# A change to a kernel

A Trainium2 kernel in raw Bass. Each change is traced through the code before it is run; then its result is given, and at the end why.

## The inputs

From the reference program:

~~~python
D_MODEL = 1024
BATCH = 1
SEQ = 512
DEPTH = 2
GRID_W = 64
CTX_LEN = 256
EPS = 1e-6
A_HEADS = 4
A_QK_DIM = 64
A_V_DIM = 2 * A_QK_DIM
B_HEADS = 8
B_HEAD_DIM = 64
A_Q_W = A_HEADS * 2 * A_QK_DIM
A_V_W = A_HEADS * A_V_DIM
B_W = B_HEADS * B_HEAD_DIM
ATTN_SPLITS = [A_Q_W, 2 * A_Q_W, 2 * A_Q_W + A_V_W, 2 * A_Q_W + A_V_W + B_W, 2 * A_Q_W + A_V_W + 2 * B_W]
ATTN_IN_W = 2 * A_Q_W + A_V_W + 3 * B_W
ATTN_OUT_W = A_V_W + B_W
Q_BLOCK = 128
NA_ROWS = 8
NA_COLS = 16
ROPE_BASE = 10000.0
CHUNK = 128
C_GROUPS = 8
C_WIDTH = D_MODEL
C_GROUP_W = C_WIDTH // C_GROUPS
PEER_HEADS = 8
N_KEYS = 128
N_EXPERTS = N_KEYS * N_KEYS
PEER_KEY_DIM = 256
PEER_HALF = PEER_KEY_DIM // 2
PEER_TOPK = 16
PEER_BLOCK = 128
N_ATTN_LAYERS = (DEPTH + 1) // 2
N_CHUNK_LAYERS = DEPTH // 2
kernel_name = "hybrid_diffattn_natten_chunkgmlp_peer_prefix"
_drawn_inputs = setup_inputs
def setup_inputs(seed: int = 0) -> dict:
    key = jax.random.key(seed)
    ks = jax.random.split(key, 26)
    D = D_MODEL
    La, Lc = N_ATTN_LAYERS, N_CHUNK_LAYERS
    def nrm(k, shape, s):
        return jax.random.normal(k, shape, jnp.float32) * s
    return {
        "x": nrm(ks[0], (BATCH, SEQ, D), 1.0),
        "c": nrm(ks[1], (BATCH, D), 1.0),
        "ctx": nrm(ks[2], (BATCH, CTX_LEN, D), 1.0),
        "c_ctx": nrm(ks[3], (D,), 1.0),
        "w_mod": nrm(ks[4], (DEPTH, D, 6 * D), D ** -0.5),
        "b_mod": nrm(ks[5], (DEPTH, 6 * D), 0.02),
        "attn_w_in": nrm(ks[6], (La, D, ATTN_IN_W), D ** -0.5),
        "attn_w_out": nrm(ks[7], (La, ATTN_OUT_W, D), ATTN_OUT_W ** -0.5),
        "lambda_q1": nrm(ks[8], (La, A_QK_DIM), 0.1),
        "lambda_k1": nrm(ks[9], (La, A_QK_DIM), 0.1),
        "lambda_q2": nrm(ks[10], (La, A_QK_DIM), 0.1),
        "lambda_k2": nrm(ks[11], (La, A_QK_DIM), 0.1),
        "subln_g": 1.0 + nrm(ks[12], (La, A_V_DIM), 0.05),
        "na_rpb": nrm(ks[13], (La, B_HEADS, 2 * NA_ROWS - 1, 2 * NA_COLS - 1), 0.5),
        "chunk_w_in": nrm(ks[14], (Lc, D, 2 * C_WIDTH), D ** -0.5),
        "chunk_b_in": nrm(ks[15], (Lc, 2 * C_WIDTH), 0.02),
        "chunk_ln_g": 1.0 + nrm(ks[16], (Lc, C_WIDTH), 0.05),
        "chunk_ln_b": nrm(ks[17], (Lc, C_WIDTH), 0.02),
        "chunk_w_s": nrm(ks[18], (Lc, C_GROUPS, CHUNK, CHUNK), CHUNK ** -0.5),
        "chunk_b_s": 1.0 + nrm(ks[19], (Lc, C_GROUPS, CHUNK), 0.05),
        "chunk_w_out": nrm(ks[20], (Lc, C_WIDTH, D), C_WIDTH ** -0.5),
        "peer_w_query": nrm(ks[21], (DEPTH, D, PEER_HEADS * PEER_KEY_DIM), D ** -0.5),
        "peer_sub_keys": nrm(ks[22], (DEPTH, PEER_HEADS, 2, N_KEYS, PEER_HALF), PEER_HALF ** -0.5),
        "peer_u": nrm(ks[23], (DEPTH, N_EXPERTS, D), D ** -0.5),
        "peer_v": nrm(ks[24], (DEPTH, N_EXPERTS, D), PEER_HEADS ** -0.5),
        "final_norm_g": 1.0 + nrm(ks[25], (D,), 0.05),
    }
def setup_inputs(seed=0):
    import zlib
    import numpy as np
    out = dict(_drawn_inputs(seed))
    spreads = {}
    factors = {'lambda_k1': 5.891, 'lambda_q2': 6.397, 'chunk_b_in': 3.39, 'chunk_ln_b': 4.607}
    for name, (base, spread) in spreads.items():
        noise = np.random.default_rng([zlib.crc32(name.encode()), seed]).standard_normal(out[name].shape)
        drawn = base * np.exp(spread * noise) if base else spread * noise
        out[name] = jnp.asarray(drawn.astype(out[name].dtype))
    for name, factor in factors.items():
        out[name] = (out[name] * factor).astype(out[name].dtype)
    return out
~~~

## The kernel

This version passes the check below. Parts that the changes do not touch are left out, as marked.

~~~python
import math
from contextlib import ExitStack
import numpy as np
import concourse.bass as bass
from concourse import mybir
F32 = mybir.dt.float32
F32R = mybir.dt.float32r
BF16 = mybir.dt.bfloat16
F16 = mybir.dt.float16
U32 = mybir.dt.uint32
ACT = mybir.ActivationFunctionType
ALU = mybir.AluOpType
AX = mybir.AxisListType.X
P = 128
D = 1024
KT = D // P
T = 512
TT = T // P
TC = 256
TK = T + TC
KK = TK // P
CW = 512
# ... lines 23 to 25 left out
HA, HB, DH = 4, 8, 64
QK_SCALE = DH ** -0.5
LAM_INIT = 0.8 - 0.6 * math.exp(-0.3 * 0)
EPS = 1e-6
PH, NKEY, TOPK = 8, 128, 16
HP = 2 * PH
NE = NKEY * NKEY
DEPTH = 2
NEG = -3.0e38
# ... lines 35 to 37 left out
NT = NE // P
NG = NKEY // 2
TD = T - P
ROUTE = (1, 2, 3, 0)
REST_AT = 13
# ... lines 43 to 54 stand in the diff
NVROW = 4
NVRAW = 5
FULL, SHORT = 4, 4
NCAND = FULL * TOPK + (TOPK - FULL) * SHORT
BASE = 17408
def at_least(eng, sem, value):
    if isinstance(value, int) and value <= 0:
        return
    eng.wait_ge(sem, value)
class Chain:
    def __init__(self, eng, sem, start=0):
        self.eng, self.sem, self.n = eng, sem, start
# ... lines 67 to 70 left out
def backbone(nc, a, out):
    with ExitStack() as ctx:
        def sb(name, kib, shape, dt=F32):
            return nc.alloc_sbuf_tensor_at(name, shape, dt, offset=BASE + int(kib * 1024))
        def sem(name):
            return ctx.enter_context(nc.semaphore(name))
# ... lines 77 to 79 left out
        ident = sb("ident", 17.25, [P, P])
        iota = sb("iota", 17.75, [P, P])
# ... lines 82 to 89 left out
        iota8 = sb("iota8", 22.75, [P, NKEY // TOPK])
        carrier = sb("carrier", 22.6875, [P, 1])
        iota16 = sb("iota16", 22.125, [P, TOPK])
# ... lines 93 to 161 left out
        qhi_first = [[sb(f"qhi{layer}_{n}", at, [P, KT, P], F32R) for n, at in enumerate(places)]
                     for layer, places in enumerate(((112, 116, 96), (112, 116, 104)))]
        qhi_ring = [sb(f"qhi{n}", at, [P, KT, P], F32R) for n, at in enumerate((96, 100, 104, 28, 32, 36))]
        rdiag = sb("rdiag", 108, [P, TT, P])
        vrow = [sb(f"vrow{n}", at, [P, D]) for n, at in enumerate((60, 64, 68, 182))]
        acc = sb("acc", 74, [P, D])
        eidx = sb("eidx", 187.5, [P, NPK], U32)
        aidx = sb("aidx", 188, [P, NPK], U32)
# ... lines 170 to 176 stand in the diff
        ohi = sb("ohi", 56, [P, KT, T], F32R)
        olo = sb("olo", 24, [P, KT, T], F32R)
# ... lines 179 to 181 left out
        ylo = sb("ylo", 88, [P, KT, T], F32R)
        mixhi = [[sb(f"mixhi{part}_{n}", at, [P, CW], F32R) for n, at in enumerate(places)]
# ... lines 184 to 189 stand in the diff
        topi = sb("topi", 181, [P, PH, 2, TOPK], U32)
        candv = sb("candv", 182, [P, PH, TOPK])
        candi = sb("candi", 182.5, [P, PH, TOPK], U32)
        shifted = sb("shifted", 183, [P, 2, PH, TOPK], U32)
        rank = sb("rank", 184, [P, 2, PH, TOPK])
        zsum = sb("zsum", 185, [P, 2, PH])
        key1 = sb("key1", 185.5, [P, PH, TOPK])
        pick = [sb(f"pick{r}", 187.5 + 2 * r, [P, 4, PH, TOPK]) for r in range(TT)]
        Vraw = [sb(f"Vraw{n}", at, [P, D]) for n, at in enumerate((108, 112, 84, 196, 200))]
        Vhi = [sb(f"Vhi{n}", at, [P, D], F32R) for n, at in enumerate((116, 120, 88))]
        Vlo = [sb(f"Vlo{n}", at, [P, D], F32R) for n, at in enumerate((124, 128, 92))]
        act = [sb(f"act{n}", at, [P, TD]) for n, at in enumerate((132, 80, 82, 72))]
        Gin = [sb(f"Gin{n}", at, [P, TD]) for n, at in enumerate((186, 204, 96, 97.5))]
# ... lines 203 to 209 stand in the diff
        ps = ctx.enter_context(nc.psum_tensor("ps", [P, 8, T], F32))
        def scores_of(u):
            b = 3 * (u % 2)
            return ps[:, b:b + 3, :].rearrange("p b n -> p (b n)").rearrange("p (m k) -> p m k", m=2)
        turned = ps[:, 6, :]
        o_bank = ps[:, 7, 0:P]
        osums = ps[:, 7, P:P + HA * TT]
# ... lines 217 to 228 left out
        slot_of, landed_by, before = [], [], []
        taken = [[] for _ in range(RING + 1)]
        for n, (kind, layer, c) in enumerate(chunks):
# ... lines 232 to 239 left out
        IN_BANKS = 6
# ... lines 241 to 250 left out
        def columns(c, f, x, xl):
            lo = ring_lo[slot_of[W_IN + c]]
            cols = slice(f * P, (f + 1) * P)
# ... lines 254 to 257 left out
        def tokens(c, x, xl, tt):
            lo = ring_lo[slot_of[W_IN + c]]
            cols = slice(tt * P, (tt + 1) * P)
# ... lines 261 to 264 left out
        for c, (name, dst) in enumerate((("rope", qaT), ("rope", kaT), ("v", va), ("copy", qbT), ("copy", kbT),
                                         ("v", vb))):
            if name == "v":
                for tt in range(KK):
                    x, xl, at = (xinhi, xinlo, tt) if tt < TT else (xchi, xclo, tt - TT)
# ... lines 270 to 356 left out
        pick_ready = sem("pick_ready")
        bias_used = sem("bias_used")
        bank_shared = sem("bank_shared")
        H_step = sem("H_step")
# ... lines 361 to 366 stand in the diff
        vrow_in = [sem(f"vrow_in{n}") for n in range(NVROW)]
        acc_done = sem("acc_done")
# ... lines 369 to 385 left out
        G_in = [sem(f"G_in{n}") for n in range(4)]
# ... lines 387 to 461 left out
        def query_bank(n):
            return ps[:, (2, 3, 1, 0)[n] if n < 4 else 2 + n % 2, :]
        R_BANK = 6
        def pair_of(m):
# ... lines 466 to 471 stand in the diff
            return 0 if m < SUM_AT else min(NPK, ((m - SUM_AT + 1) * NPK + NT - SUM_AT - 4) // (NT - SUM_AT - 3))
        n_mixer = [KT, 2 * KT]
        n_peer = [KT, 2 * KT]
        def chunk_used(n):
            kind, layer, c = chunks[n]
            if kind == "attn_in":
# ... lines 478 to 487 left out
        def _(sp):
# ... lines 489 to 491 left out
            sp.dma_start(ident[:, :], a["ident"]).then_inc(consts_in, 16)
            def load_chunk(n):
                if before[n] is not None:
                    sp.wait_ge(*chunk_used(before[n]))
                kind, layer, c = chunks[n]
# ... lines 497 to 522 left out
            for dst, name in ((cosT, "cosT"), (sinT, "sinT"), (rot, "rot"), (lamin, "lam"), (sublg, "subln_g"),
                              (iota, "iota"), (iota16, "iota16"), (iota8, "iota8"),
                              (fing, "final_g"), (bu, "bu"), (mask, "mask"), (ones_row, "ones_row")):
                sp.dma_start(dst[tuple(slice(None) for _ in dst.shape)], a[name]).then_inc(tab_in, 16)
            events = [(KT * (c - 1), 1, c) for c in range(2, NIN)]
            events += [(PART_AT[mbefore[m]], 0, m) for m in range(SOON, PARTS * NCH)]
            for _, what, n in sorted(events):
                (load_chunk if what else load_mod_part)(n)
# ... lines 531 to 539 stand in the diff
                else:
                    sp.wait_ge(bias_used, h - 1)
                sp.dma_start(btab[h % 2][:, :, :, :], a["btab"][2 * h:2 * h + 2].rearrange("h p s k -> p h s k")
                             ).then_inc(bias_in[h % 2], 16)
                if h == 1:
                    sp.wait_ge(zeros_ready, 1)
                    for n in range(NZERO):
# ... lines 547 to 553 left out
            def load_V(layer, m):
# ... lines 555 to 562 left out
                else:
                    sp.wait_ge(pick_ready, (layer + 1) * TT)
                sp.dma_start(Vraw[m % NVRAW][:, :], a["V"][layer, m // 2, m % 2]).then_inc(V_in[m % NVRAW], 16)
            def load_act(layer, m):
                if m >= 4:
                    sp.wait_ge(H_ready, layer * NT + m - 3)
                elif m == 0:
                    sp.wait_ge(pick_ready, (layer + 1) * TT)
# ... lines 571 to 573 left out
                sp.dma_start(act[m % 4][:, :], act_dram[layer][m, :, P:T]).then_inc(act_in[m % 4], 16)
            def load_gates(layer, m):
                if m >= 4:
# ... lines 577 to 583 stand in the diff
                        sp.wait_ge(up_mm, layer * NT + 2 * (pair - 2))
                    sp.dma_start(Uraw[pair % 3][:, :, :], a["UT"][layer, pair]).then_inc(U_in[pair % 3], 16)
                for pair in range(3):
                    load_U(pair)
                for m in range(NT):
                    if m % 2 == 0 and 2 <= m < NT - 4:
# ... lines 590 to 601 stand in the diff
                    load_act(layer, m)
                load_gates(layer, 2)
# ... lines 604 to 633 left out
        def _(act_e):
# ... lines 635 to 676 left out
            def row_to_sbuf(n):
                act_e.wait_ge(row_mm, n + 1)
                nc.scalar.copy(modrow[:, n, :], ps[0:2, n, :]).then_inc(row_out, 1)
# ... lines 680 to 716 left out
            def probsT_out(u, n):
# ... lines 718 to 721 left out
                nc.scalar.copy(ATbuf[u % 2][:, b0 * P:b1 * P], turned[:, 0:(b1 - b0) * P]).then_inc(probsT_ready, 1)
# ... lines 723 to 764 left out
            def split_query(layer, n):
                w = W_Q[layer] + n // 4
                slot, cols = query_tile(layer, n)
# ... lines 768 to 773 left out
                nc.scalar.copy(qhi_of(layer, n)[:, :, :], ring[slot][:, :, cols]).then_inc(U_hi, 1)
# ... lines 775 to 777 left out
            def peer_route(layer):
# ... lines 779 to 783 left out
                def split_U(m):
                    slot, cols = pair_of(m)
# ... lines 786 to 791 left out
                    nc.scalar.copy(Uhi[(HP + m) % 3][:, :, :], Uraw[slot][:, :, cols]).then_inc(U_hi, 1)
# ... lines 793 to 805 left out
                def gelu(m):
                    i = layer * NT + m
# ... lines 808 to 813 stand in the diff
                for m in range(NT):
                    if 1 <= m < NT - 2:
# ... lines 816 to 818 left out
                        store_act(m - 1)
                    if m in EXP_AT:
# ... lines 821 to 826 stand in the diff
                        split_V(layer, 1)
                store_act(NT - 1)
# ... lines 829 to 876 left out
        def _(pe):
            def chunk_landed(n):
                pe.wait_ge(w_in[slot_of[n]], landed_by[n])
            def modulation(i):
# ... lines 881 to 883 left out
                for j in range(4):
                    col = (4 * i + j) * 2
                    mm = nc.tensor.matmul(ps[:, 7, col:col + 1], macc[:, i % 2, j * P:(j + 1) * P],
                                          ones[:, 0:1], start=True, stop=True)
                mm.then_inc(mod_mm, 1)
            def modulation_rows(n):
# ... lines 890 to 896 left out
                mm.then_inc(row_mm, 1)
            def modulation_columns(n):
# ... lines 899 to 903 left out
                mm.then_inc(mod_mm, 1)
# ... lines 905 to 1037 left out
            def mix_products(g, ready, count, tile, sem, bias=None, after=None):
                for k in range(KT):
                    pe.wait_ge(mix_split, g * KT + k + 1)
                    pe.wait_ge(ready, count + k + 1)
                    for j in range(4):
# ... lines 1043 to 1046 left out
                        if k == KT - 1:
                            if bias is not None:
                                mm = bias(g, bank)
                            mm.then_inc(sem, 1)
                    if k < KT - 1:
                        mm.then_inc(mix_used, 1)
                    if after is not None:
                        after(k)
            def weights_still(hi, lo):
                def tile(g, k, j):
                    cols = slice(j * P, j * P + P)
# ... lines 1058 to 1067 left out
            def v_bias(g, bank):
                cols = slice((g - 2) * CW, (g - 1) * CW)
# ... lines 1070 to 1072 left out
            def peer_route(layer):
                def key_scores(n):
# ... lines 1075 to 1077 left out
                    for r in range(TT):
                        mm = nc.tensor.matmul(ps[:, 4 + n % 2, r * P:(r + 1) * P], qT[n % 2][:, r * P:(r + 1) * P],
                                              keysT[:, n, :], start=True, stop=True)
                    mm.then_inc(score_done, 1)
                def query(n, k):
                    slot, cols = query_tile(layer, n)
                    hi, lo = qhi_of(layer, n)[:, k, :], ring_lo[slot][:, k, cols]
                    for j, (w, x) in enumerate(((hi, xhi), (hi, xlo), (lo, xhi))):
                        mm = nc.tensor.matmul(query_bank(n), w, x[:, k, :],
# ... lines 1087 to 1089 left out
                for k in range(KT):
                    pe.wait_ge(x_split, 2 * layer * KT + k + 1)
                    for n in range(NQ1):
                        mm = query(n, k)
                        if k == KT - 1:
                            mm.then_inc(q_mm, 1)
                pe.wait_ge(keys_in, 16 * (layer + 1))
                for n in range(NQ1, HP):
# ... lines 1098 to 1101 left out
                    for k in range(KT):
                        mm = query(n, k)
                    mm.then_inc(q_mm, 1)
# ... lines 1105 to 1107 left out
                def up(m):
# ... lines 1109 to 1113 left out
                    at_least(pe, act_done, i - 1)
                    slot, cols = pair_of(m)
                    for k in range(KT):
                        hi, lo = Uhi[(HP + m) % 3][:, k, :], Ulo[slot][:, k, cols]
                        for j, (w, x) in enumerate(((hi, xhi), (hi, xlo), (lo, xhi))):
# ... lines 1119 to 1127 stand in the diff
                    pe.wait_ge(H_ready, i + 1)
                    for d in range(KT):
                        if m == 0 and d == 6:
                            pe.wait_ge(act_done, (layer + 1) * NT)
                        cols = slice(d * P, (d + 1) * P)
                        for j, (w, x) in enumerate(((Vhi, Hhi), (Vhi, Hlo), (Vlo, Hhi))):
                            mm = nc.tensor.matmul(down_bank(d)[:, P:T], w[m % 3][:, cols], x[m % 3][:, :],
                                                  start=(m == 0 and j == 0), stop=(m == NT - 1 and j == 2))
                        if m == NT - 1:
                            if d == 0:
                                pe.wait_ge(acc_done, (layer + 1) * NPK)
                            mm = nc.tensor.transpose(down_bank(d)[:, 0:P], acc[:, cols], ident[:, :])
                            mm.then_inc(dn_last, 1)
                    if m < NT - 1:
                        mm.then_inc(dn_mm, 1)
# ... lines 1143 to 1164 left out
            for g in range(KT):
                at_least(pe, y_ready, g - 1)
                for tt in range(TT):
                    mm = nc.tensor.matmul(ps[:, 4 + g % 2, tt * P:(tt + 1) * P], vsb[:, tt, g * P:(g + 1) * P],
                                          wsT[:, g, :], start=True, stop=True)
                mm.then_inc(sv_mm, 1)
# ... lines 1171 to 1178 left out
        def _(pool):
            def mix_rest(i0, i1):
                for i in range(i0, i1):
                    pool.wait_ge(mix_hi, i + 1)
                    n = mix_slot(i)
                    nc.gpsimd.tensor_tensor(ring_lo[n][:, mix_row(i), :], ring[n][:, mix_row(i), :],
                                            mixhi_of(i)[:, :].bitcast(F32), ALU.subtract).then_inc(mix_split, 1)
# ... lines 1186 to 1189 left out
            def peer_rests(layer):
                pair(2 * layer + 2, 0)
                for n in range(HP):
# ... lines 1193 to 1196 left out
                    slot, cols = query_tile(layer, n)
# ... lines 1198 to 1200 left out
                for m in range(REST_AT):
                    pool.wait_ge(U_hi, layer * NW + HP + m + 1)
                    slot, cols = pair_of(m)
                    nc.gpsimd.tensor_tensor(Ulo[slot][:, :, cols], Uraw[slot][:, :, cols],
                                            Uhi[(HP + m) % 3][:, :, :].bitcast(F32),
                                            ALU.subtract).then_inc(U_split, 1)
            def put_gates(layer):
# ... lines 1208 to 1213 stand in the diff
                    for k in range(TOPK):
                        nc.gpsimd.indirect_dma_start(
                            G_dram[layer].rearrange("m p (t o) -> (m p t) o", o=1),
                            bass.IndirectOffsetOnAxis(ap=gidx[r][:, h * TOPK + k:h * TOPK + k + 1], axis=0),
                            pick[r][:, 3, h, k:k + 1], None, compute_op=ALU.add).then_inc(G_put[r], 16)
            def peer_rows(layer):
                def gather_act(p):
                    nc.gpsimd.indirect_dma_start(
                        picked[:, :, :].rearrange("p h k -> p (h k)")[:, p:p + 1], None,
                        act_dram[layer].rearrange("m p (t o) -> (m p t) o", o=1),
                        bass.IndirectOffsetOnAxis(ap=aidx[:, p:p + 1], axis=0)).then_inc(picked_in[p // TOPK], 16)
# ... lines 1225 to 1247 left out
            for k in range(KT):
                pool.wait_ge(y_hi, k + 1)
                nc.gpsimd.tensor_tensor(ylo[:, k, :], yT[:, k, :], yhi[:, k, :].bitcast(F32),
                                        ALU.subtract).then_inc(y_split, 1)
# ... lines 1252 to 1256 left out
        def _(dve):
# ... lines 1258 to 1275 left out
            def stats(n):
                width, inv = NORMS[n][1], RINV[n]
                if n >= 2:
                    dve.wait_ge(sq_summed, (n - 1) * len(SUMMED))
                    nc.vector.tensor_scalar(roots[:, 0, :], ps[:, NORM_BANK[n], 0:TT], EPS, 1.0 / (D * D),
                                            ALU.add, ALU.mult).then_inc(ms_ready, 1)
# ... lines 1282 to 1306 left out
            def scaled(n):
# ... lines 1308 to 1315 left out
                for k in range(KT):
                    scale = fing[:, k:k + 1] if sc is None else mods[:, layer, sc + k, who:who + 1]
                    nc.vector.scalar_tensor_tensor(out=dst[:, k, :], in0=src[:, k, :], scalar=scale,
                                                   in1=inv, op0=ALU.mult, op1=ALU.mult).then_inc(x_scaled, 1)
# ... lines 1320 to 1323 left out
            def sum_part(m):
# ... lines 1325 to 1331 left out
                for k in range(rows):
# ... lines 1333 to 1335 left out
                    else:
                        ins = nc.vector.scalar_tensor_tensor(out=macc[:, i % 2, :], in0=w, scalar=c,
                                                             in1=macc[:, i % 2, :], op0=ALU.mult, op1=ALU.add)
# ... lines 1339 to 1341 left out
            def rest_of_in(i):
                n = W_IN + i // KT
                dve.wait_ge(in_hi, i + 1)
# ... lines 1345 to 1351 stand in the diff
            modulation(0, sc1, g1, 2)
            scaled(0)
# ... lines 1354 to 1360 left out
            for k in range(KT):
                rest_of_x(0, k)
# ... lines 1363 to 1368 stand in the diff
                if i + 4 < NIN * KT:
                    rest_of_in(i + 4)
# ... lines 1371 to 1376 left out
                if i - 1 in ROPE_AT:
# ... lines 1378 to 1381 left out
                    nc.vector.tensor_tensor(ropes[rope], ropes[rope], ropetmp[:, :], ALU.add).then_inc(rope_out, 1)
# ... lines 1383 to 1396 left out
            def maxima(u):
                kind, h, qt = units[u]
# ... lines 1399 to 1402 left out
                else:
                    step(nc.vector.tensor_reduce(mxc[:, u % 2, :], scores_of(u)[:, :, T:TK], AX, ALU.max))
                    row = NA_ROWS - 1 - 2 * qt
                    for m in range(2):
                        near = scores_of(u)[:, m, 0:T]
                        last = nc.vector.tensor_tensor_reduce(
                            out=near, in0=near,
                            in1=btab[h % 2][:, m, row:row + NA_ROWS, :].rearrange("p r c -> p (r c)"),
                            scale=1.0, scalar=mxc[:, u % 2, m:m + 1], op0=ALU.add, op1=ALU.max,
# ... lines 1412 to 1415 left out
                nc.vector.tensor_scalar(nmx[:, j:j + 2], mx[:, j:j + 2], -QK_SCALE, None,
                                        ALU.mult).then_inc(nmax_ready, 1)
            def probabilities(u):
                kind, h, qt = units[u]
# ... lines 1420 to 1437 left out
                last.then_inc(probs_ready, 1)
            def mean_squares():
# ... lines 1440 to 1443 left out
                nc.vector.scalar_tensor_tensor(out=oms[:, 0, :], in0=osums, scalar=float(D // P), in1=oms[:, 1, :],
                                               op0=ALU.mult, op1=ALU.add).then_inc(oms_ready, 1)
# ... lines 1446 to 1483 left out
            def add_projection(layer):
                for f in range(KT):
                    dve.wait_ge(h_mm, layer * KT + f + 1)
                    nc.vector.scalar_tensor_tensor(out=hT[:, f, :], in0=ps[:, f, :],
                                                   scalar=mods[:, layer, g1 + f, 0:1], in1=hT[:, f, :],
                                                   op0=ALU.mult, op1=ALU.add).then_inc(h_added, 1)
# ... lines 1490 to 1492 left out
            def peer_route(layer):
                def rest_of_U(m):
                    slot, cols = pair_of(m)
                    dve.wait_ge(U_hi, layer * NW + HP + m + 1)
                    nc.vector.tensor_tensor(Ulo[slot][:, :, cols], Uraw[slot][:, :, cols],
                                            Uhi[(HP + m) % 3][:, :, :].bitcast(F32), ALU.subtract).then_inc(U_rest, 1)
                def picks(order):
# ... lines 1500 to 1505 left out
                    def top16(rows, vals, ids, src, points):
# ... lines 1507 to 1511 left out
                        for i in rows:
                            last = nc.vector.max_index(ids(i)[:, 0:8], vals(i)[:, 0:8], src(i))
# ... lines 1514 to 1516 left out
                        for i in rows:
                            last = nc.vector.match_replace(src(i), vals(i)[:, 0:8], src(i), NEG)
# ... lines 1519 to 1521 left out
                        for i in rows:
                            last = nc.vector.max(vals(i)[:, 8:16], src(i))
# ... lines 1524 to 1526 left out
                        for i in rows:
                            last = nc.vector.max_index(ids(i)[:, 8:16], vals(i)[:, 8:16], src(i))
# ... lines 1529 to 1534 left out
                    for a0, a1, nb in ((0, FULL, TOPK), (FULL, TOPK, SHORT)):
                        shape = [P, PH, a1 - a0, nb]
                        c0 = 0 if a0 == 0 else FULL * TOPK
                        last = nc.vector.tensor_tensor(
# ... lines 1539 to 1559 left out
                    shape = [P, PH, TOPK, TOPK]
                    for half, keys in enumerate((key1[:, :, :], chosen[:, 2, :, :])):
                        step(nc.vector.tensor_tensor(eq[:, :, :, :],
                                                     iota16[:, :].unsqueeze(1).unsqueeze(1).to_broadcast(shape),
                                                     rank[:, half, :, :].unsqueeze(3).to_broadcast(shape),
                                                     ALU.is_equal))
                        step(nc.vector.tensor_tensor(eq[:, :, :, :], eq[:, :, :, :],
                                                     topi[:, :, half, :].unsqueeze(2).to_broadcast(shape), ALU.mult))
                        between(10 + 2 * half)
                        step(nc.vector.tensor_reduce(keys, eq[:, :, :, :], AX, ALU.add))
                        between(11 + 2 * half)
# ... lines 1571 to 1581 stand in the diff
                    nc.vector.tensor_scalar(aidx[:, :].rearrange("p (h k) -> p h k", h=PH), key1[:, :, :],
                                            float(T), row_no[:, 0:1], ALU.mult, ALU.add).then_inc(idx_ready, 1)
                def weights(order):
                    chosen = pick[ROUTE[order]]
                    dve.wait_ge(gate_exp, layer * TT + order + 1)
                    step(nc.vector.tensor_reduce(zsum[:, 0, :], chosen[:, 3, :, :], AX, ALU.add))
                    step(nc.vector.reciprocal(zsum[:, 1, :], zsum[:, 0, :]))
# ... lines 1589 to 1600 stand in the diff
                    picks(order)
# ... lines 1602 to 1608 stand in the diff
                    nc.vector.tensor_tensor(Vlo[m % 3][:, :], Vraw[m % NVRAW][:, :], Vhi[m % 3][:, :].bitcast(F32),
# ... lines 1610 to 1616 stand in the diff
                    i = layer * NT + m
                    dve.wait_ge(H_step, i + 1)
# ... lines 1619 to 1621 left out
                def rest_of_H(m):
                    i = layer * NT + m
                    dve.wait_ge(H_hi, i + 1)
                    nc.vector.tensor_tensor(Hlo[m % 3][:, :], Hf[m % 2][:, :], Hhi[m % 3][:, :].bitcast(F32),
                                            ALU.subtract).then_inc(H_ready, 1)
                def add_row(p):
                    h, k = p // TOPK, p % TOPK
                    if k == 0:
                        dve.wait_ge(picked_in[h], 16 * TOPK * (layer + 1))
# ... lines 1631 to 1653 left out
                for d in range(KT):
                    dve.wait_ge(dn_last, layer * KT + d + 1)
                    nc.vector.scalar_tensor_tensor(out=hT[:, d, :], in0=down_bank(d),
                                                   scalar=mods[:, layer, g2 + d, 0:1], in1=hT[:, d, :],
                                                   op0=ALU.mult, op1=ALU.add).then_inc(dn_added, 1)
# ... lines 1659 to 1669 left out
            for tt in range(TT):
                for c in range(2):
                    last = nc.vector.bn_stats(bnst[:, tt, c, :], vsb[:, tt, c * CW:(c + 1) * CW])
                step(last)
                last = nc.vector.bn_aggr(bnag[:, tt, :], bnst[:, tt, :, :])
            step(last)
            nc.vector.tensor_scalar(rstd[:, 0, :], bnag[:, :, 1], EPS, None, ALU.add).then_inc(var_ready, 1)
            dve.wait_ge(std_ready, 1)
            step(nc.vector.reciprocal(rstd[:, 1, :], rstd[:, 0, :]))
            for tt in range(TT):
# ... lines 1680 to 1682 left out
                nc.vector.tensor_tensor(row, row, lnb[:, :], ALU.add).then_inc(v_normed, 1)
            dve.wait_ge(u_gelu, KT)
            for g in range(KT):
# ... lines 1686 to 1690 left out
                nc.vector.tensor_tensor(yT[:, g, :], svb[:, g % 2, :], uT[:, g, :], ALU.mult).then_inc(y_ready, 1)
# ... lines 1692 to 1701 left out
    axis, half, i = d // 32, d % 32 // 16, d % 16
# ... lines 1703 to 1714 left out
        "iota": np.tile(np.arange(P, dtype=f), (P, 1)), "iota16": np.tile(np.arange(TOPK, dtype=f), (P, 1)),
        "iota8": np.tile(np.arange(0, NKEY, TOPK, dtype=f), (P, 1)),
# ... lines 1717 to 1761 left out
~~~

## The check

Each version is built for the chip and then run in the instruction-level simulator with its race detector on. The run must end, and the outputs must be finite and agree with the reference within bounds. A version can fail by a data race, a semaphore race, a deadlock, NaN or inf, wrong values, a read of memory that it has not written, or a refusal by the build. The simulator fills memory that was never written with NaN and refuses most reads of bytes that still belong to an earlier tile. The race detector takes semaphore waits and drains, with what follows from them, as order. Queue order serves between TensorE's matmuls and transposes, except in the row-tile case below; on another engine it does not order a compute instruction's write after an earlier compute instruction's read, whatever the distance. It also counts as data races, when nothing orders them, two engines on one PSUM bank and 32-partition quadrant, reads included; two matmuls from different row tiles of one tiling mode into one bank and quadrant; and two Pool instructions in which different Q7 cores both read or both write the same 16 partitions, the cores being counted from each operand's start partition. A wait on an engine's compute instruction covers its earlier compute instructions. Most reads of SBUF or PSUM bytes last written under another tensor's name are refused, padding included.

## Change 1, to the kernel above

~~~diff
--- before.py
+++ after.py
@@ -43,12 +43,23 @@
 POINTS = 14
 EXP_AT = {11: 0, 26: 1, 40: 2, 54: 3}
 WEIGHTS_AT = 56
-PUTS = ((0, 0), (0, 1), (0, 2), (1, 0), (0, 3), (1, 1), (0, 4), (2, 0), (1, 2), (0, 5), (2, 1), (1, 3),
-        (0, 6), (2, 2), (1, 4), (0, 7), (2, 3), (1, 5), (2, 4), (1, 6), (2, 5), (1, 7), (2, 6), (2, 7))
-NZ = 3 * P // 2
-ZROWS = 16
-ZERO_AT = 40
-NZERO = NE * TD // (P * ZROWS * NZ)
+PUTS = ((0, 0), (0, 1), (0, 2), (0, 3), (1, 0), (0, 4), (1, 1), (0, 5), (1, 2), (0, 6), (1, 3), (0, 7),
+        (1, 4), (1, 5), (1, 6), (1, 7))
+PUT_TILES = (1, 2)
+HOT_TILE = 3
+PD = P * len(PUT_TILES)
+ZROWS = 8
+ZERO_AT = 36
+NZERO = NT // ZROWS
+TOK = 8
+NB = P // TOK
+CHT = 32
+NCHT = P // CHT
+NPIECE = 4
+TURN_AT = 58
+HOTS_AT = 64
+NHI = NKEY // TOPK
+GSCALE = float(2 ** 15)
 LEAD = 112
 NPK = PH * TOPK
 SUM_AT = 8
@@ -170,7 +181,7 @@
         picked = sb("picked", 188.5, [P, PH, TOPK])
         row_no = sb("row_no", 22.625, [P, TT])
         gidx = [sb(f"gidx{r}", 187.5 + 2 * r, [P, NPK], U32) for r in range(TT)]
-        zeros = sb("zeros", 206, [P, NZ])
+        zeros = sb("zeros", 23, [P, PD])
         act_st = [sb("act_st0", 196, [P, T]), sb("act_st1", 20, [P, T])]
         qT = [sb(f"qT{n}", 24 + 2 * n, [P, T]) for n in range(2)]
         ring_lo = [sb(f"ring_lo{n}", 134 + 16 * n, [P, KT, CW], F32R) for n in range(RING + 1)]
@@ -184,6 +195,18 @@
                  for part, places in enumerate(((72, 74, 104, 106), (120, 122, 124, 126)))]
         keysT = sb("keysT", 198, [P, HP, NKEY])
         S = sb("S", 108, [P, HP, TT, NKEY])
+        hot_hi = sb("hot_hi", 140, [P, 2, P // 2, NHI], F16)
+        hot_lo = sb("hot_lo", 143, [P, P // 2, TOPK], F16)
+        hot_at = sb("hot_at", 145, [P, P // 2, NHI], F16)
+        Ahot = [sb(f"Ahot{n}", at, [P, 2, TOK, P], F16) for n, at in enumerate((148, 156, 180))]
+        Bhot = [sb(f"Bhot{n}", at, [P, TOK, P], F16) for n, at in enumerate((154, 162, 184))]
+        wpart = sb("wpart", 136, [P, 2, P], F16)
+        wleft = sb("wleft", 137, [P, P])
+        pick2 = sb("pick2", 137.5, [P, P], F16)
+        iotah = sb("iotah", 139, [P, P], F16)
+        G_st = [sb("G_st0", 24, [P, NKEY, CHT]), sb("G_st1", 164, [P, NKEY, CHT])]
+        key1u = sb("key1u", 186, [P, 3, PH, TOPK], U32)
+        pickT = sb("pickT", 204, [P, 4, P])
         eq = sb("eq", 140, [P, PH, TOPK, TOPK])
         cand = sb("cand", 140, [P, 2, PH, NCAND])
         topv = sb("topv", 180, [P, PH, 2, TOPK])
@@ -203,7 +226,9 @@
         Hf = [sb(f"Hf{n}", 24 + 2 * n, [P, TD]) for n in range(2)]
         Hhi = [sb(f"Hhi{n}", 28 + 2 * n, [P, TD], F32R) for n in range(3)]
         Hlo = [sb(f"Hlo{n}", 34 + 2 * n, [P, TD], F32R) for n in range(3)]
-        G_dram = [nc.dram_tensor(f"G_scratch{layer}", (NT, P, TD), F32, kind="Internal").ap()
+        G_dram = [nc.dram_tensor(f"G_scratch{layer}", (NT, P, PD), F32, kind="Internal").ap()
+                  for layer in range(DEPTH)]
+        GH_dram = [nc.dram_tensor(f"GH_scratch{layer}", (NT, P, P), F32, kind="Internal").ap()
                   for layer in range(DEPTH)]
         act_dram = [nc.dram_tensor(f"act_scratch{layer}", (NT, P, T), F32, kind="Internal").ap()
                     for layer in range(DEPTH)]
@@ -361,6 +386,12 @@
         zeros_ready = sem("zeros_ready")
         G_zeroed = sem("G_zeroed")
         G_put = [sem(f"G_put{r}") for r in range(TT)]
+        pickT_out = sem("pickT_out")
+        pickT_mm = sem("pickT_mm")
+        hot_ready = sem("hot_ready")
+        G_mm = sem("G_mm")
+        G_out = sem("G_out")
+        G_stored = [sem(f"G_stored{n}") for n in range(2)]
         act_done = sem("act_done")
         idx_ready = sem("idx_ready")
         picked_in = [sem(f"picked_in{h}") for h in range(PH)]
@@ -466,6 +497,11 @@
             return m // 2 % 3, slice(m % 2 * P, m % 2 * P + P)
         def up_bank(m):
             return ps[:, m % 2, :]
+        def hot_bank(half):
+            return ps[:, 2 + half % 4, :]
+        def batches_after(m):
+            b = m - HOTS_AT
+            return [b // 2] if 0 <= b < 2 * NB and b % 2 == 0 else []
         def down_bank(d):
             return ps[:, (d + 2) % KT, :]
         def sums_until(m):
@@ -531,9 +567,8 @@
             for n in range(W_OUT, W_OUT + NOUT):
                 load_chunk(n)
             def zero_gates(layer, n):
-                flat = G_dram[layer].rearrange("m p t -> (m p t)").rearrange("(p n z) -> p n z", p=P, z=NZ)
-                sp.dma_start(flat[:, n * ZROWS:(n + 1) * ZROWS, :],
-                             zeros[:, :].unsqueeze(1).to_broadcast([P, ZROWS, NZ])).then_inc(G_zeroed, 16)
+                sp.dma_start(G_dram[layer][n * ZROWS:(n + 1) * ZROWS].rearrange("m p t -> p m t"),
+                             zeros[:, :].unsqueeze(1).to_broadcast([P, ZROWS, PD])).then_inc(G_zeroed, 16)
             for h in range(HB // 2):
                 if h < 2:
                     sp.wait_ge(proj_mm, len(in_jobs))
@@ -577,7 +612,14 @@
                     sp.wait_ge(H_ready, layer * NT + m - 3)
                 elif m >= 2:
                     sp.wait_ge(up_mm, (layer + 1) * NT)
-                sp.dma_start(Gin[m % 4][:, :], G_dram[layer][m]).then_inc(G_in[m % 4], 16)
+                sp.dma_start(Gin[m % 4][:, 0:PD], G_dram[layer][m]).then_inc(G_in[m % 4], 16)
+                sp.dma_start(Gin[m % 4][:, PD:TD], GH_dram[layer][m]).then_inc(G_in[m % 4], 16)
+            def store_gates(layer, c, piece):
+                if piece == 0:
+                    sp.wait_ge(G_out, (layer * NCHT + c + 1) * (CHT // 4))
+                keys = slice(piece * NKEY // NPIECE, (piece + 1) * NKEY // NPIECE)
+                sp.dma_start(GH_dram[layer][keys, :, c * CHT:(c + 1) * CHT].rearrange("m p t -> p m t"),
+                             G_st[c % 2][:, keys, :]).then_inc(G_stored[c % 2], 16)
             def peer_loads(layer):
                 def load_U(pair):
                     if pair >= 3:
@@ -590,12 +632,17 @@
                         load_U(m // 2 + 2)
                     if layer == 0 and ZERO_AT <= m < ZERO_AT + 2 * NZERO and m % 2 == 1:
                         zero_gates(1, (m - ZERO_AT) // 2)
+                    piece = (m - HOTS_AT) // 2 - NB // NCHT
+                    if m % 2 == 0 and 0 <= piece < NCHT * NPIECE:
+                        store_gates(layer, piece // NPIECE, piece % NPIECE)
                     if m == LEAD:
                         load_V(layer, 0)
                         load_V(layer, 1)
                         load_act(layer, 0)
-                for r in range(1, TT):
+                for r in PUT_TILES:
                     sp.wait_ge(G_put[r], 16 * NPK * (layer + 1))
+                for n in range(2):
+                    sp.wait_ge(G_stored[n], 16 * NPIECE * (layer + 1) * NCHT // 2)
                 load_gates(layer, 0)
                 load_gates(layer, 1)
                 for m in range(1, 4):
@@ -808,6 +855,17 @@
                     act_e.wait_ge(up_mm, i + 1)
                     at_least(act_e, act_stored[m % 2], 16 * (i // 2))
                     nc.scalar.activation(act_st[m % 2][:, :], up_bank(m), ACT.Gelu_apprx_tanh).then_inc(act_done, 1)
+                def gates_out(b):
+                    c = b * TOK // CHT
+                    if b * TOK % CHT == 0:
+                        at_least(act_e, G_stored[c % 2], 16 * NPIECE * (layer * NCHT // 2 + c // 2))
+                    for i in range(2):
+                        half = (layer * NB + b) * 2 + i
+                        act_e.wait_ge(G_mm, half + 1)
+                        t0 = b * TOK % CHT + 4 * i
+                        nc.scalar.activation(G_st[c % 2][:, :, t0:t0 + 4].rearrange("p i t -> p t i"),
+                                             hot_bank(half).rearrange("p (t i) -> p t i", t=4), ACT.Copy,
+                                             scale=1.0 / GSCALE).then_inc(G_out, 1)
                 def store_act(m):
                     act_e.wait_ge(act_done, layer * NT + m + 1)
                     act_e.dma_start(act_dram[layer][m], act_st[m % 2][:, :]).then_inc(act_stored[m % 2], 16)
@@ -821,6 +879,8 @@
                         r = ROUTE[EXP_AT[m]]
                         act_e.wait_ge(gate_logits, layer * TT + EXP_AT[m] + 1)
                         nc.scalar.activation(pick[r][:, 3, :, :], pick[r][:, 3, :, :], ACT.Exp).then_inc(gate_exp, 1)
+                    for b in batches_after(m):
+                        gates_out(b)
                     if m == NT - 3:
                         split_V(layer, 0)
                     if m == NT - 2:
@@ -1119,9 +1179,33 @@
                             mm = nc.tensor.matmul(up_bank(m), w, x[:, k, :],
                                                   start=(k == 0 and j == 0), stop=(k == KT - 1 and j == 2))
                     mm.then_inc(up_mm, 1)
+                def turn_picks():
+                    pe.wait_ge(pick_ready, layer * TT + ROUTE.index(HOT_TILE) + 1)
+                    for n in range(4):
+                        mm = nc.tensor.transpose(ps[:, 7, n * P:(n + 1) * P],
+                                                 pick[HOT_TILE][:, n, :, :].rearrange("p h k -> p (h k)"), ident[:, :])
+                    mm.then_inc(pickT_mm, 1)
+                def gate_weights(b):
+                    n = layer * NB + b
+                    pe.wait_ge(hot_ready, n + 1)
+                    for i in range(2):
+                        half = n * 2 + i
+                        at_least(pe, G_out, half - 3)
+                        for t in range(4 * i, 4 * i + 4):
+                            for w in range(2):
+                                mm = nc.tensor.matmul(hot_bank(half)[:, t % 4 * P:(t % 4 + 1) * P],
+                                                      Bhot[b % 3][:, t, :], Ahot[b % 3][:, w, t, :],
+                                                      start=(w == 0), stop=(w == 1))
+                        mm.then_inc(G_mm, 1)
                 for m in range(NT):
                     up(m)
+                    if m == TURN_AT:
+                        turn_picks()
+                    for b in batches_after(m):
+                        gate_weights(b)
             def peer_dense(layer):
+                pe.wait_ge(G_out, (layer + 1) * P // 4)
+                pe.wait_ge(pickT_out, layer + 1)
                 for m in range(NT):
                     i = layer * NT + m
                     pe.wait_ge(V_split, i + 1)
@@ -1208,6 +1292,7 @@
                 pool.wait_ge(G_zeroed, 16 * NZERO * (layer + 1))
                 for order, h in PUTS:
                     r = ROUTE[order]
+                    assert r in PUT_TILES
                     if h == 0:
                         pool.wait_ge(pick_ready, layer * TT + order + 1)
                     at_least(pool, G_put[r], 16 * (layer * NPK + h * TOPK))
@@ -1345,7 +1430,6 @@
                 nc.vector.tensor_tensor(ring_lo[slot_of[n]][:, i % KT, :], slots[n][:, i % KT, :],
                                         inhi[i % 4][:, :].bitcast(F32), ALU.subtract).then_inc(in_split, 1)
             dve.wait_ge(consts_in, 64)
-            nc.vector.memset(zeros[:, :], 0.0).then_inc(zeros_ready, 1)
             stats(0)
             step(nc.vector.memset(zero_row[:, :], 0.0))
             stats(1)
@@ -1363,6 +1447,7 @@
             dve.wait_ge(tab_in, 16 * 12)
             step(nc.vector.tensor_tensor(lamtmp[:, :, :], lamin[:, 0:4:2, :], lamin[:, 1:4:2, :], ALU.mult))
             step(nc.vector.tensor_reduce(lamv[:, 0:2], lamtmp[:, :, :], AX, ALU.add))
+            nc.vector.memset(zeros[:, :], 0.0).then_inc(zeros_ready, 1)
             nc.vector.tensor_scalar(subg8[:, :], sublg[:, :], (1.0 - LAM_INIT) * D, None, ALU.mult
                                     ).then_inc(lam_sum, 1)
             for i in range(NIN * KT):
@@ -1571,11 +1656,19 @@
                     nc.vector.tensor_tensor(chosen[:, 3, :, :], candv[:, :, :],
                                             candv[:, :, 0:1].to_broadcast([P, PH, TOPK]), ALU.subtract
                                             ).then_inc(gate_logits, 1)
+                    if r == HOT_TILE:
+                        step(nc.vector.tensor_copy(key1u[:, 0, :, :], key1[:, :, :]))
+                        nc.vector.tensor_scalar(key1u[:, 1, :, :], key1u[:, 0, :, :], NKEY - TOPK, None,
+                                                ALU.bitwise_and)
+                        step(nc.vector.tensor_scalar(key1u[:, 2, :, :], key1u[:, 0, :, :], TOPK - 1, None,
+                                                     ALU.bitwise_and))
+                        nc.vector.tensor_copy(chosen[:, 0:2, :, :], key1u[:, 1:3, :, :])
+                        return
                     step(nc.vector.scalar_tensor_tensor(out=key1[:, :, :], in0=key1[:, :, :], scalar=float(NKEY),
                                                         in1=chosen[:, 2, :, :], op0=ALU.mult, op1=ALU.add))
-                    if r > 0:
+                    if r in PUT_TILES:
                         nc.vector.tensor_scalar(gidx[r][:, :].rearrange("p (h k) -> p h k", h=PH), key1[:, :, :],
-                                                float(TD), row_no[:, r - 1:r], ALU.mult, ALU.add)
+                                                float(PD), row_no[:, r - 1:r], ALU.mult, ALU.add)
                         return
                     nc.vector.tensor_scalar(eidx[:, :].rearrange("p (h k) -> p h k", h=PH), key1[:, :, :],
                                             float(layer * NE), None, ALU.add)
@@ -1589,12 +1682,54 @@
                     nc.vector.tensor_tensor(chosen[:, 3, :, :], chosen[:, 3, :, :],
                                             zsum[:, 1, :].unsqueeze(2).to_broadcast([P, PH, TOPK]), ALU.mult
                                             ).then_inc(pick_ready, 1)
+                def turned():
+                    dve.wait_ge(pickT_mm, layer + 1)
+                    nc.vector.tensor_copy(pickT[:, :, :].rearrange("p n t -> p (n t)"), ps[:, 7, :]
+                                          ).then_inc(pickT_out, 1)
+                def hot_weights():
+                    dve.wait_ge(pickT_out, layer + 1)
+                    step(nc.vector.tensor_copy(iotah[:, :], iota[:, :]))
+                    step(nc.vector.tensor_copy(pick2[:, :], pickT[:, 2, :]))
+                    step(nc.vector.tensor_scalar(wleft[:, :], pickT[:, 3, :], GSCALE, None, ALU.mult))
+                    step(nc.vector.tensor_copy(wpart[:, 0, :], wleft[:, :]))
+                    step(nc.vector.tensor_tensor(wpart[:, 1, :], wleft[:, :], wpart[:, 0, :], ALU.subtract))
+                def hot_parts(half):
+                    cols = slice(half * P // 2, (half + 1) * P // 2)
+                    at_least(dve, hot_ready, layer * NB + half * NB // 2)
+                    nc.vector.tensor_tensor(hot_lo[:, :, :],
+                                            iota16[:, :].unsqueeze(1).to_broadcast([P, P // 2, TOPK]),
+                                            pickT[:, 1, cols].unsqueeze(2).to_broadcast([P, P // 2, TOPK]),
+                                            ALU.is_equal)
+                    shape = [P, P // 2, NHI]
+                    step(nc.vector.tensor_tensor(hot_at[:, :, :], iota8[:, :].unsqueeze(1).to_broadcast(shape),
+                                                 pickT[:, 0, cols].unsqueeze(2).to_broadcast(shape),
+                                                 ALU.is_equal))
+                    for w in range(2):
+                        last = nc.vector.tensor_tensor(hot_hi[:, w, :, :], hot_at[:, :, :],
+                                                       wpart[:, w, cols].unsqueeze(2).to_broadcast(shape),
+                                                       ALU.mult)
+                    step(last)
+                def one_hots(b):
+                    n = layer * NB + b
+                    at_least(dve, G_mm, n * 2 - 4)
+                    t0 = b % (NB // 2) * TOK
+                    shape = [P, TOK, P]
+                    nc.vector.tensor_tensor(
+                        Bhot[b % 3][:, :, :], iotah[:, :].unsqueeze(1).to_broadcast(shape),
+                        pick2[:, b * TOK:(b + 1) * TOK].unsqueeze(2).to_broadcast(shape), ALU.is_equal)
+                    shape = [P, TOK, NHI, TOPK]
+                    for w in range(2):
+                        last = nc.vector.tensor_tensor(
+                            Ahot[b % 3][:, w, :, :].rearrange("p t (a b) -> p t a b", b=TOPK),
+                            hot_hi[:, w, t0:t0 + TOK, :].unsqueeze(3).to_broadcast(shape),
+                            hot_lo[:, t0:t0 + TOK, :].unsqueeze(2).to_broadcast(shape), ALU.mult)
+                    last.then_inc(hot_ready, 1)
                 dve.wait_ge(S_ready, (layer + 1) * HP)
                 if layer == 0:
                     step(nc.vector.tensor_tensor_reduce(
                         out=eq[:, 0, 0:PH, :].rearrange("p j k -> p (j k)"), in0=ident[:, :],
                         in1=iota[:, :], scale=1.0, scalar=0.0, op0=ALU.mult, op1=ALU.add, accum_out=row_no[:, 0:1]))
-                for r in range(1, TT - 1):
+                for r in range(1, len(PUT_TILES)):
                     if layer == 0:
                         nc.vector.tensor_scalar(row_no[:, r:r + 1], row_no[:, 0:1], float(r * P), None, ALU.add)
                 for order in range(TT):
@@ -1602,7 +1737,15 @@
                 for m in range(REST_AT + (TT - 1) * POINTS, NT):
                     if m == WEIGHTS_AT:
                         weights(TT - 1)
+                    if m == TURN_AT + 2:
+                        turned()
+                        hot_weights()
+                    if m in (HOTS_AT - 2, HOTS_AT + NB - 2):
+                        hot_parts((m - HOTS_AT + 2) // NB)
                     rest_of_U(m)
+                    b = (m - HOTS_AT + 1) // 2
+                    if m % 2 == 1 and 0 <= b < NB:
+                        one_hots(b)
             def peer_dense(layer):
                 def rest_of_V(m):
                     dve.wait_ge(V_hi, layer * NT + m + 1)
@@ -1610,7 +1753,7 @@
                                             ALU.subtract).then_inc(V_split, 1)
                 def gated(m):
                     dve.wait_ge(act_in[m % 4], 16 * (layer * NT // 4 + m // 4 + 1))
-                    dve.wait_ge(G_in[m % 4], 16 * (layer * NT // 4 + m // 4 + 1))
+                    dve.wait_ge(G_in[m % 4], 32 * (layer * NT // 4 + m // 4 + 1))
                     nc.vector.tensor_tensor(Hf[m % 2][:, :], act[m % 4][:, :], Gin[m % 4][:, :], ALU.mult
                                             ).then_inc(H_step, 1)
                 def rounded(m):
~~~

### Trace

1. Hunks in order.
 - Constants: PUTS keeps orders 0 and 1; PD=256, NZERO=16, NB=16, NCHT=4, NHI=8.
 - `zeros` moves to 23.
 - New fp16 tiles, `G_st`, `key1u`, `pickT`.
 - `G_dram` narrows; `GH_dram` is new.
 - Six semaphore names; hot banks 2-5.
 - SP: zeroing, two gate loads, `store_gates`, new waits.
 - ACT: `gates_out`.
 - PE: `turn_picks` (bank 7), `gate_weights`.
 - Pool: an assert.
 - DVE: moved memset, key split, `turned`, `hot_weights`, `hot_parts`, `one_hots`, `G_in` step 32.

2. Layout (KiB). `hot_hi` 140-142, `hot_lo` 143-145, `hot_at` 145-146. Ahot is 4 KiB each: 148-152, 156-160, 180-184. Bhot is 2 KiB each: 154-156, 162-164, 184-186. `wpart` 136-136.5, `wleft` 137-137.5, `pick2` 137.5-137.75, `iotah` 139-139.25. `G_st` 24-40 and 164-180, `key1u` 186-187.5, `pickT` 204-206, `zeros` 23-24. The new tiles are mutually disjoint. `pick` starts at 187.5, clear of `key1u`.

3. Do they hit live older tiles? S (108-140), eq, topv through key1 belong to `picks`, which ends before the DVE loop starts at m=13+42=55. `hot_weights` runs at m=60, and its chained steps cover earlier DVE reads, including the unstepped `aidx` read of `key1`. `keysT` (198-206) was last read by PE key scores; DVE passed `S_ready`. `qT` and `qhi_ring` (24-40) are finished before PE reaches m=64, and ACT writes `G_st0` only after `G_mm`. U placement is left out. `load_U` waits for `up_mm` before reusing a raw pair, which would suit remainders kept in place, but this is not proof.

4. `vrow3` is 182-186, over Ahot[2] and Bhot[2]. Could Pool gather there during route? The row-gather lines are left out. The visible activation gathers need the activation scratch, which is complete only after all `up`s, past batch 15 at m=94. No printed line shows an early row gather; the question stays with unseen lines.

5. Names: `sb("pick2", ...)` repeats the name produced by `sb(f"pick{r}")` at r=2. The Python variables `pick2` and `pick[2]` stay distinct, with addresses 137.5 and 191.5. Whether the allocator renames, accepts or refuses a repeated label is not shown. A real risk, but no printed rule decides it.

6. Zeroing. Each DMA covers 8 key rows, [128,8,256] on both sides; 16 DMAs cover 128 rows. Layer 1 runs odd m=37 (n=0) through 67 (n=15). `zeros_ready` follows the moved memset and is waited for at h=1. Earlier occupants of 23-24 are left out. Printed neighbours end at 22.78.

7. Scatter. `gidx = expert*256 + row_no[r-1]`, with row_no 0 = p and 1 = p+128. `range(1, 2)` fills exactly column 1. The maximum is below 2^22, so fp32 is exact. PUTS has eight heads of order 0 (tile 1) and eight of order 1 (tile 2), matching SP's `for r in PUT_TILES` waits.

8. Hot key. `key1u` casts key1 to U32; masks 112 and 15 split seven bits. A step stands between cast and masks, and the step on the second mask covers the first before the copy. The copy fills planes 0 and 1; plane 2 is key2, plane 3 the weight. `pick_ready` on later `weights(2)` covers them. PE waits for layer*4+3, since `ROUTE.index(3)` is 2. The fp32 transposes fill bank 7 at 0, 128, 256 and 384, then `pickT_mm`.

9. Bank 7 is read by `turned` at DVE m=60, which has already supplied U remainders through 59, enough for PE m=58. No cycle. PE waits for `pickT_out` before dense writes to bank 7.

10. Values. Weights at most 1 become at most 32768, finite in fp16. The second fp16 part holds the remainder. iota8 is 0,16,...,112; iota16 is 0..15. The product of the one-hots selects key1. `Bhot` selects key2. `Bhot.T @ Ahot` gives row key2, column key1, summed over 128 picks, the layout of `GH_dram[key1, key2, token]`.

11. PSUM flags: each token slice does w=0 start, w=1 stop, before the next slice starts. The Trainium skill's PSUM page says `first_mm` clears the bank's bits but not data. The next slice clears only bits of finished slices, so sums survive. Width is 4*128=512 fp32, one bank.

12. Bank reuse: half 4 waits for `G_out` 1; half 31 waits for 28, the release of half 27. In layer 1, half 32 follows a dense phase that already waited for 32. Before half 0, `hot_ready` transitively brings DVE's `S_ready`, closing older reads of banks 4 and 5; the query outputs precede those scores.

13. Ahot rotation: b=3 waits for `G_mm` 2 (batch 0); b=15 waits for 26 (batch 12). First DVE batch at m=63, last at 93; PE uses them at 64 and 94. `hot_parts(1)` at m=78 waits for `hot_ready` 8, reached at m=77. `one_hots(8)` starts at 79 with t0=0. Its inputs are stepped.

14. `G_st`: batch 0 writes tokens 0-7, batch 3 tokens 24-31. SP stores pieces at m=72 through 102, waiting for `G_out` 8,16,24,32. At m=72 U pair 38 is already issued, so PE may reach m=77 while batch 3 is due at 70: no deadlock. ACT reuses slot 0 at batch 8 (m=80) after `G_stored[0]` 64, issued by SP at 72-78. The last chunk likewise finds slot 1 at 64.

15. Dense H tiles reuse 24-40. SP waits for both `G_stored` values at 128 per layer before issuing gates; DVE's `G_in` wait carries that order before the first H write. Gin[1] over `pickT` follows through `G_out`, `G_mm`, `hot_ready`.

16. Two loads add 16+16 to one `G_in[m%4]`. The wait is 32 at m=0 and 32*32=1024 at m=124. The next use of the slot waits for H, so no third load can fill the count. The skill's DMA page requires the full increments; both are required here. Tokens 0:256 are tiles 1,2 and 256:384 tile 3.

17. Legality: matmuls are fp16 by fp16 into fp32 PSUM; ACT and DVE, never Pool, read PSUM. `ACT.Copy` writes SBUF through [4,128] views of matching shape.

18. The printed order and arithmetic close. The riskiest new access is the shared reuse of `G_st0` by H, closed by `sp.wait_ge(G_stored[n], ...)`. The remaining doubts are the repeated `pick2` label, unseen occupants of 23-24 and 164-180, and the row gathers. The forecast leans to a pass, with a build refusal the main alternative.

Verdict before the run: it passes the check (chance of passing: 62 in 100).

### Result

The version passed the check. It also gave the right result on a Trainium2 chip.

## Why change 1 passed

A near version failed with a semaphore race:

~~~text
SemaphoreRace: DVE (I-31161) waits for semaphore $230 G_in0 >= 16, which can be met by SP (I-675) (incremented it to 16) and also by SP (I-676) (incremented it to 32): on hardware the wait may pass after either.
~~~

From that version to this one:

~~~diff
--- before.py
+++ after.py
@@ -1754,5 +1754,5 @@
                 def gated(m):
                     dve.wait_ge(act_in[m % 4], 16 * (layer * NT // 4 + m // 4 + 1))
-                    dve.wait_ge(G_in[m % 4], 16 * (layer * NT // 4 + m // 4 + 1))
+                    dve.wait_ge(G_in[m % 4], 32 * (layer * NT // 4 + m // 4 + 1))
                     nc.vector.tensor_tensor(Hf[m % 2][:, :], act[m % 4][:, :], Gin[m % 4][:, :], ALU.mult
                                             ).then_inc(H_step, 1)
~~~

The easiest break is the gate load. `load_gates` now issues two DMAs into `Gin[m % 4]`, one from `G_dram` and one from `GH_dram`, each with `.then_inc(G_in[m % 4], 16)`. `gated` reads the whole tile, so both must have landed. The line that keeps it right is `dve.wait_ge(G_in[m % 4], 32 * (layer * NT // 4 + m // 4 + 1))`: 32 at m=0 and 1024 at m=124 in layer 0, the full sum of both increments. Within a layer no later load can fill the count, because for m >= 4 SP first waits for `H_ready` at `layer * NT + m - 3`, which needs `gated(m - 4)` finished.

The near version differs only in the factor 16. Its message says the DVE wait `G_in0 >= 16` can be met by SP I-675 and also by SP I-676, so it does not show which part of the tile has arrived. The message names no tiles; these are likely the two loads for m=0. The deciding rule comes from the message and agrees with the Trainium skill's DMA page: DMAs in flight on one semaphore can fill each other's count, and only the full total shows that all data landed. Before the change one DMA per slot use made the factor 16 exact. This version also gave the right result on a chip; no chip result is given for the near version.

The trace in hindsight. Step 16 decided it: both increments, the 32 and 1024 thresholds, and the H wait that bars a third load.

Step 3 is false in "topv through key1 belong to `picks`": that range holds `zsum`, which `weights(TT - 1)` uses at m=56, inside the loop. Nothing breaks, since `Bhot[2]` over it is first written by `one_hots(2)` at m=67, and the chained steps of `hot_weights` at m=60 stand between and cover the earlier DVE reads.

Steps 3, 4 and 6 leaned on left-out lines for U placement, row gathers and the earlier occupants of 23-24. The pass settles those for the check, and shows that the repeated `pick2` label of step 5 is accepted.

To carry over. When a change splits one DMA into two that increment the same semaphore, check that the consumer's wait asks for the full sum of both and that the next load into that slot cannot start before the consumer has passed it.
